# Rework of the early rotation pipeline in the second attention mixer: work shared between the Pool and Vector engines, and the value tiles turned inside the same loop

A Trainium2 kernel in raw Bass, reviewed for correctness before it was run.

## The reference

~~~python
import math
import jax, jax.numpy as jnp
from jax import lax
import numpy as np
D_MODEL = 1024
BATCH = 1
SEQ = 1024
DEPTH = 2
DEC_BATCH = 8
DEC_SEQ = 1
PAST_LEN = 4096
PAGE_SIZE = 128
HEAD_DIM = 64
ROT_DIM = HEAD_DIM // 4
ROPE_THETA = 500000.0
DILATED_GROUPS = ((128, 1), (512, 4), (2048, 16))
N_GROUPS_A = len(DILATED_GROUPS)
N_HEADS_A = D_MODEL // HEAD_DIM
N_HEADS_B = D_MODEL // HEAD_DIM
N_KV_HEADS_B = 2
GQA_B = N_HEADS_B // N_KV_HEADS_B
WINDOW_B = 128
BLOCK_B = 128
D_FF = 2816
CONV_W = 3
N_MIXERS = 2
N_LAYERS_A = (DEPTH + 1) // 2
N_LAYERS_B = DEPTH // 2
ALPHA = (2.0 * DEPTH) ** 0.25
BETA = (8.0 * DEPTH) ** -0.25
LN_EPS = 1e-5
NEG_INF = -1e30
SCALE = 1.0 / math.sqrt(HEAD_DIM)
kernel_name = "hybrid_dilated_swa_sink_convffn_step"
def rope(x, pos):
    half = ROT_DIM // 2
    inv_freq = ROPE_THETA ** (-jnp.arange(half, dtype=jnp.float32) * 2.0 / ROT_DIM)
    ang = pos.astype(jnp.float32)[:, None] * inv_freq[None, :]
    ang = ang.reshape((ang.shape[0],) + (1,) * (x.ndim - 3) + (half,))
    cos, sin = jnp.cos(ang), jnp.sin(ang)
    x1, x2, rest = x[..., :half], x[..., half:ROT_DIM], x[..., ROT_DIM:]
    return jnp.concatenate([(x1 * cos - x2 * sin).astype(x.dtype),
                            (x2 * cos + x1 * sin).astype(x.dtype), rest], axis=-1)
def layer_norm(x, g, b):
    xf = x.astype(jnp.float32)
    mu = xf.mean(-1, keepdims=True)
    var = jnp.square(xf - mu).mean(-1, keepdims=True)
    return ((xf - mu) * lax.rsqrt(var + LN_EPS) * g + b).astype(x.dtype)
def band_pair(xb):
    prev = jnp.concatenate([jnp.zeros_like(xb[:, :1]), xb[:, :-1]], axis=1)
    return jnp.concatenate([prev, xb], axis=2)
def masked_softmax_lse(s, mask):
    s = jnp.where(mask, s, NEG_INF)
    m = s.max(axis=-1, keepdims=True)
    e = jnp.exp(s - m)
    den = e.sum(axis=-1, keepdims=True)
    return e / den, (m + jnp.log(den))[..., 0]
def sink_softmax(s, mask, sinks):
    sink = sinks.astype(jnp.float32).reshape((1, N_KV_HEADS_B, GQA_B) + (1,) * (s.ndim - 3))
    s = jnp.where(mask, s, NEG_INF)
    m = jnp.maximum(s.max(axis=-1, keepdims=True), sink)
    e = jnp.exp(s - m)
    return e / (e.sum(axis=-1, keepdims=True) + jnp.exp(sink - m))
def merge_by_denominator(outs, lses):
    o = jnp.stack(outs)
    w = jax.nn.softmax(jnp.stack(lses), axis=0)
    return jnp.sum(w[..., None] * o, axis=0)
def a_project(x, pos, w_qkv):
    B, T, _ = x.shape
    qkv = (x @ w_qkv).reshape(B, T, N_GROUPS_A, 3, N_HEADS_A, HEAD_DIM)
    return rope(qkv[:, :, :, 0], pos), rope(qkv[:, :, :, 1], pos), qkv[:, :, :, 2]
def dilated_band_attention(q, k, v, win, dil):
    B, S, H, Dh = q.shape
    band = win // dil
    L = S // dil
    nb = -(-L // band)
    Lp = nb * band
    def to_classes(t):
        t = t.reshape(B, L, dil, H, Dh).transpose(0, 2, 1, 3, 4).reshape(B * dil, L, H, Dh)
        return jnp.pad(t, ((0, 0), (0, Lp - L), (0, 0), (0, 0))).reshape(B * dil, nb, band, H, Dh)
    qb = to_classes(q)
    kk = band_pair(to_classes(k))
    vv = band_pair(to_classes(v))
    s = jnp.einsum('nbqhd,nbphd->nhbqp', qb, kk).astype(jnp.float32) * SCALE
    i = jnp.arange(band)[:, None]
    p = jnp.arange(2 * band)[None, :]
    dist = band + i - p
    blk = jnp.arange(nb)[:, None, None]
    mask = (dist >= 0) & (dist <= band) & ((blk > 0) | (p >= band))
    probs, lse = masked_softmax_lse(s, mask)
    o = jnp.einsum('nhbqp,nbphd->nbqhd', probs, vv)
    o = o.reshape(B, dil, Lp, H, Dh)[:, :, :L].transpose(0, 2, 1, 3, 4).reshape(B, S, H, Dh)
    lse = lse.transpose(0, 2, 3, 1).reshape(B, dil, Lp, H)[:, :, :L].transpose(0, 2, 1, 3).reshape(B, S, H)
    return o, lse
def mixer_a_prompt(x, pos, w_qkv, w_o):
    B, S, _ = x.shape
    q, k, v = a_project(x, pos, w_qkv)
    outs, lses, states = [], [], []
    for g, (win, dil) in enumerate(DILATED_GROUPS):
        o, lse = dilated_band_attention(q[:, :, g], k[:, :, g], v[:, :, g], win, dil)
        outs.append(o)
        lses.append(lse)
        keep = min(win, S)
        states.append(jnp.stack([k[:, S - keep:, g], v[:, S - keep:, g]], axis=1))
    y = merge_by_denominator(outs, lses).astype(x.dtype).reshape(B, S, N_HEADS_A * HEAD_DIM) @ w_o
    return y, states
def mixer_a_sample(x, pos, bufs, w_qkv, w_o):
    B, T, _ = x.shape
    q, k, v = a_project(x, pos, w_qkv)
    outs, lses, states = [], [], []
    for g, (win, dil) in enumerate(DILATED_GROUPS):
        buf = bufs[g]
        L = buf.shape[2]
        new_st = jnp.concatenate([buf[:, :, T:], jnp.stack([k[:, :, g], v[:, :, g]], axis=1)], axis=2)
        idx = L + jnp.arange(T)[:, None] - dil * jnp.arange(win // dil + 1)[None, :]
        valid = idx >= 0
        in_head = (idx < T)[None, None, :, :, None, None]
        g_head = buf[:, :, jnp.clip(idx, 0, T - 1)]
        g_tail = new_st[:, :, jnp.clip(idx - T, 0, L - 1)]
        kvg = jnp.where(in_head, g_head, g_tail)
        s = jnp.einsum('bthd,btkhd->bhtk', q[:, :, g], kvg[:, 0]).astype(jnp.float32) * SCALE
        probs, lse = masked_softmax_lse(s, valid[None, None])
        outs.append(jnp.einsum('bhtk,btkhd->bthd', probs, kvg[:, 1]))
        lses.append(lse.transpose(0, 2, 1))
        states.append(new_st)
    y = merge_by_denominator(outs, lses).astype(x.dtype).reshape(B, T, N_HEADS_A * HEAD_DIM) @ w_o
    return y, states
def b_project(x, pos, w_qkv, b_qkv):
    B, T, _ = x.shape
    qkv = x @ w_qkv + b_qkv
    nq = N_HEADS_B * HEAD_DIM
    nkv = N_KV_HEADS_B * HEAD_DIM
    q = rope(qkv[..., :nq].reshape(B, T, N_KV_HEADS_B, GQA_B, HEAD_DIM), pos)
    k = rope(qkv[..., nq:nq + nkv].reshape(B, T, N_KV_HEADS_B, HEAD_DIM), pos)
    v = qkv[..., nq + nkv:].reshape(B, T, N_KV_HEADS_B, HEAD_DIM)
    return q, k, v
def mixer_b_prompt(x, pos, w_qkv, b_qkv, sinks, w_o, b_o):
    B, S, _ = x.shape
    q, k, v = b_project(x, pos, w_qkv, b_qkv)
    nb = S // BLOCK_B
    qb = q.reshape(B, nb, BLOCK_B, N_KV_HEADS_B, GQA_B, HEAD_DIM)
    kk = band_pair(k.reshape(B, nb, BLOCK_B, N_KV_HEADS_B, HEAD_DIM))
    vv = band_pair(v.reshape(B, nb, BLOCK_B, N_KV_HEADS_B, HEAD_DIM))
    s = jnp.einsum('bnqhgd,bnphd->bhgnqp', qb, kk).astype(jnp.float32) * SCALE
    i = jnp.arange(BLOCK_B)[:, None]
    p = jnp.arange(2 * BLOCK_B)[None, :]
    dist = BLOCK_B + i - p
    blk = jnp.arange(nb)[:, None, None]
    mask = (dist >= 0) & (dist < WINDOW_B) & ((blk > 0) | (p >= BLOCK_B))
    probs = sink_softmax(s, mask, sinks)
    o = jnp.einsum('bhgnqp,bnphd->bnqhgd', probs, vv).astype(x.dtype).reshape(B, S, N_HEADS_B * HEAD_DIM)
    keep = min(WINDOW_B, S)
    return o @ w_o + b_o, jnp.stack([k[:, S - keep:], v[:, S - keep:]], axis=1)
def mixer_b_sample(x, pos, buf, w_qkv, b_qkv, sinks, w_o, b_o):
    B, T, _ = x.shape
    q, k, v = b_project(x, pos, w_qkv, b_qkv)
    L = buf.shape[2]
    kf = jnp.concatenate([buf[:, 0], k], axis=1)
    vf = jnp.concatenate([buf[:, 1], v], axis=1)
    s = jnp.einsum('bthgd,brhd->bhgtr', q, kf).astype(jnp.float32) * SCALE
    dist = L + jnp.arange(T)[:, None] - jnp.arange(L + T)[None, :]
    mask = (dist >= 0) & (dist < WINDOW_B)
    probs = sink_softmax(s, mask, sinks)
    o = jnp.einsum('bhgtr,brhd->bthgd', probs, vf).astype(x.dtype).reshape(B, T, N_HEADS_B * HEAD_DIM)
    return o @ w_o + b_o, jnp.stack([kf[:, T:], vf[:, T:]], axis=1)
def conv_ffn(x, prev, w_up, conv_w, conv_b, w_down):
    T = x.shape[1]
    gu = x @ w_up
    g, u = gu[..., :D_FF], gu[..., D_FF:]
    gfull = jnp.concatenate([prev.astype(g.dtype), g], axis=1)
    gc = conv_b + sum(conv_w[j] * gfull[:, j:j + T] for j in range(CONV_W))
    return (jax.nn.silu(gc) * u) @ w_down, gfull[:, T:]
def setup_inputs(seed: int = 0) -> dict:
    key = jax.random.key(seed)
    ks = jax.random.split(key, 24)
    f32 = jnp.float32
    def nrm(k, shape, scale):
        return jax.random.normal(k, shape, f32) * scale
    x_prompt = nrm(ks[0], (BATCH, SEQ, D_MODEL), 1.0)
    x_sample = nrm(ks[1], (DEC_BATCH, DEC_SEQ, D_MODEL), 1.0)
    cache_a1 = nrm(ks[2], (N_LAYERS_A, DEC_BATCH, 2, min(DILATED_GROUPS[0][0], PAST_LEN), N_HEADS_A, HEAD_DIM), 1.0)
    cache_a2 = nrm(ks[3], (N_LAYERS_A, DEC_BATCH, 2, min(DILATED_GROUPS[1][0], PAST_LEN), N_HEADS_A, HEAD_DIM), 1.0)
    cache_a3 = nrm(ks[4], (N_LAYERS_A, DEC_BATCH, 2, min(DILATED_GROUPS[2][0], PAST_LEN), N_HEADS_A, HEAD_DIM), 1.0)
    cache_b = nrm(ks[5], (N_LAYERS_B, DEC_BATCH, 2, min(WINDOW_B, PAST_LEN), N_KV_HEADS_B, HEAD_DIM), 1.0)
    state_ffn = nrm(ks[6], (DEPTH, DEC_BATCH, CONV_W - 1, D_FF), 1.0)
    wa = nrm(ks[7], (N_LAYERS_A, D_MODEL, N_GROUPS_A, 3, N_HEADS_A * HEAD_DIM), D_MODEL ** -0.5)
    w_qkv_a = (wa * jnp.array([1.0, 1.0, BETA], f32)[:, None]).reshape(N_LAYERS_A, D_MODEL, -1)
    w_o_a = nrm(ks[8], (N_LAYERS_A, N_HEADS_A * HEAD_DIM, D_MODEL), (N_HEADS_A * HEAD_DIM) ** -0.5 * BETA)
    col_scale_b = jnp.concatenate([jnp.ones(((N_HEADS_B + N_KV_HEADS_B) * HEAD_DIM,), f32),
                                   jnp.full((N_KV_HEADS_B * HEAD_DIM,), BETA, f32)])
    w_qkv_b = nrm(ks[9], (N_LAYERS_B, D_MODEL, (N_HEADS_B + 2 * N_KV_HEADS_B) * HEAD_DIM), D_MODEL ** -0.5) * col_scale_b
    b_qkv_b = nrm(ks[10], (N_LAYERS_B, (N_HEADS_B + 2 * N_KV_HEADS_B) * HEAD_DIM), 0.02)
    sinks_b = nrm(ks[11], (N_LAYERS_B, N_HEADS_B), 0.5)
    w_o_b = nrm(ks[12], (N_LAYERS_B, N_HEADS_B * HEAD_DIM, D_MODEL), (N_HEADS_B * HEAD_DIM) ** -0.5 * BETA)
    b_o_b = nrm(ks[13], (N_LAYERS_B, D_MODEL), 0.02)
    w_up = nrm(ks[14], (DEPTH, D_MODEL, 2 * D_FF), D_MODEL ** -0.5)
    conv_w = nrm(ks[15], (DEPTH, CONV_W, D_FF), 0.5)
    conv_b = nrm(ks[16], (DEPTH, D_FF), 0.02)
    w_down = nrm(ks[17], (DEPTH, D_FF, D_MODEL), D_FF ** -0.5 * BETA)
    ln_g = 1.0 + nrm(ks[18], (DEPTH, 2, D_MODEL), 0.02)
    ln_b = nrm(ks[19], (DEPTH, 2, D_MODEL), 0.02)
    return {"x_prompt": x_prompt, "x_sample": x_sample,
            "cache_a1": cache_a1, "cache_a2": cache_a2, "cache_a3": cache_a3,
            "cache_b": cache_b, "state_ffn": state_ffn,
            "w_qkv_a": w_qkv_a, "w_o_a": w_o_a,
            "w_qkv_b": w_qkv_b, "b_qkv_b": b_qkv_b, "sinks_b": sinks_b, "w_o_b": w_o_b, "b_o_b": b_o_b,
            "w_up": w_up, "conv_w": conv_w, "conv_b": conv_b, "w_down": w_down,
            "ln_g": ln_g, "ln_b": ln_b}
def reference(x_prompt, x_sample, cache_a1, cache_a2, cache_a3, cache_b, state_ffn,
              w_qkv_a, w_o_a, w_qkv_b, b_qkv_b, sinks_b, w_o_b, b_o_b,
              w_up, conv_w, conv_b, w_down, ln_g, ln_b):
    caches_a = (cache_a1, cache_a2, cache_a3)
    pos_p = jnp.arange(x_prompt.shape[1], dtype=jnp.int32)
    pos_s = PAST_LEN + jnp.arange(x_sample.shape[1], dtype=jnp.int32)
    xp, xs = x_prompt, x_sample
    new_a_p = [[] for _ in range(N_GROUPS_A)]
    new_a_s = [[] for _ in range(N_GROUPS_A)]
    new_b_p, new_b_s, new_f_p, new_f_s = [], [], [], []
    for i in range(DEPTH):
        j = i // N_MIXERS
        if i % N_MIXERS == 0:
            hp, st_p = mixer_a_prompt(xp, pos_p, w_qkv_a[j], w_o_a[j])
            hs, st_s = mixer_a_sample(xs, pos_s, [c[j] for c in caches_a], w_qkv_a[j], w_o_a[j])
            for g in range(N_GROUPS_A):
                new_a_p[g].append(st_p[g])
                new_a_s[g].append(st_s[g])
        else:
            hp, st_p = mixer_b_prompt(xp, pos_p, w_qkv_b[j], b_qkv_b[j], sinks_b[j], w_o_b[j], b_o_b[j])
            hs, st_s = mixer_b_sample(xs, pos_s, cache_b[j], w_qkv_b[j], b_qkv_b[j], sinks_b[j], w_o_b[j], b_o_b[j])
            new_b_p.append(st_p)
            new_b_s.append(st_s)
        xp = layer_norm(ALPHA * xp + hp, ln_g[i, 0], ln_b[i, 0])
        xs = layer_norm(ALPHA * xs + hs, ln_g[i, 0], ln_b[i, 0])
        zeros_prev = jnp.zeros((xp.shape[0], CONV_W - 1, D_FF), xp.dtype)
        fp, sp = conv_ffn(xp, zeros_prev, w_up[i], conv_w[i], conv_b[i], w_down[i])
        fs, ss = conv_ffn(xs, state_ffn[i], w_up[i], conv_w[i], conv_b[i], w_down[i])
        new_f_p.append(sp)
        new_f_s.append(ss)
        xp = layer_norm(ALPHA * xp + fp, ln_g[i, 1], ln_b[i, 1])
        xs = layer_norm(ALPHA * xs + fs, ln_g[i, 1], ln_b[i, 1])
    return (xp, xs,
            jnp.stack(new_a_p[0]), jnp.stack(new_a_s[0]),
            jnp.stack(new_a_p[1]), jnp.stack(new_a_s[1]),
            jnp.stack(new_a_p[2]), jnp.stack(new_a_s[2]),
            jnp.stack(new_b_p), jnp.stack(new_b_s),
            jnp.stack(new_f_p), jnp.stack(new_f_s))
_drawn_inputs = setup_inputs
def setup_inputs(seed=0):
    import zlib
    import numpy as np
    out = dict(_drawn_inputs(seed))
    spreads = {}
    factors = {'sinks_b': 25.268, 'b_o_b': 3.823, 'conv_b': 8.0}
    for name, (base, spread) in spreads.items():
        noise = np.random.default_rng([zlib.crc32(name.encode()), seed]).standard_normal(out[name].shape)
        drawn = base * np.exp(spread * noise) if base else spread * noise
        out[name] = __import__('jax').numpy.asarray(drawn.astype(out[name].dtype))
    for name, factor in factors.items():
        out[name] = (out[name] * factor).astype(out[name].dtype)
    return out
~~~

## The kernel before

This version passed the check below.

Parts that the change does not touch are left out, as marked.

~~~python
import math
from contextlib import ExitStack
import numpy as np
import concourse.bass as bass
from concourse import mybir
F32 = mybir.dt.float32
F32R = mybir.dt.float32r
ALU = mybir.AluOpType
ACT = mybir.ActivationFunctionType
AX_X = mybir.AxisListType.X
P = 128
D = 1024
SEQ = 1024
NS = 8
T = SEQ + NS
PAST = 4096
HD = 64
NH = D // HD
ROT = HD // 4
THETA = 500000.0
GROUPS = ((128, 1), (512, 4), (2048, 16))
NG = len(GROUPS)
DIL = [d for _, d in GROUPS]
NKV_B = 2
GQA_B = NH // NKV_B
DFF = 2816
ALPHA = (2.0 * 2) ** 0.25
LN_EPS = 1e-5
SCALE = 1.0 / math.sqrt(HD)
BIG = 1e30
KT = D // P
PAIRS = NH // 2
QT = SEQ // P
FT = DFF // P
CHUNKS = ((0, 352), (352, 352), (704, T - 704))
NCH = len(CHUNKS)
CW = 352
KEYS = 128
# ... lines 39 to 48 left out
def semaphore(nc, name, sems):
    sems.append(nc.alloc_semaphore(name))
# ... lines 51 to 83 left out
SUPER = QT // 2
CHUNKS_AT = ((0, 1, 2), (3, 4), (5, 6), (7, 8))
SPLIT_AT = {0: 1, 1: 2, 3: 3}
TURNED_AT = ((0,), (1, 2), (3, 4), (5,))
# ... lines 88 to 95 left out
def mixer_a(nc, x_hi, x_lo, dram, s_roll):
    ctx = ExitStack()
    sems = []
    with ctx:
        def sb(name, shape, dt=F32):
            return ctx.enter_context(nc.sbuf_tensor("a_" + name, shape, dt))
        def ps(name):
            return ctx.enter_context(nc.psum_tensor("a_" + name, [P, 512], F32))
        def sem(name):
            return semaphore(nc, "a_" + name, sems)
# ... lines 106 to 134 left out
        with ExitStack() as lent:
            def sb_lent(name, shape):
                return lent.enter_context(nc.sbuf_tensor("a_" + name, shape, F32R))
# ... lines 138 to 163 left out
        RD = len(ring)
# ... lines 165 to 184 left out
        NI = PAIRS * NG
        NB = NI * 3
        NU = NI * SUPER
# ... lines 188 to 310 left out
        def _(act):
            def split_w(b):
                act.wait_ge(w_in[b % 2], 16 * (b // 2 + 1))
                need(act, s_gemm, 3 * (b - 1))
                act.copy(w_hi[:, b % 2], raw[:, b % 2]).then_inc(s_whi, 1)
            split_w(0)
            for i in range(KT):
                act.wait_ge(x_in[i], 16)
                act.copy(x_hi[:, i, :], o[:, (i % 6) // NG, i % NG, :]).then_inc(s_xhi, 1)
            def copy_stats(q):
                need(act, s_sttr, q)
                need(act, s_stout, 16 * (q - 1))
                act.copy(stT[:, :], x_bank[0:96, 0:P]).then_inc(s_stcp, 1)
            def weigh(q):
                need(act, s_dd, q)
# ... lines 326 to 348 left out
            def high_probs(u):
                need(act, s_pv, 2 * u)
                for j in range(2):
                    c0 = 2 * first_key(u, j)
                    need(act, s_ptr, 2 * u + j + 1)
                    act.copy(pt_hi[:, j, c0:], pt_bank[j][:, c0:]).then_inc(s_pthi, 1)
            def high_v(u, i, s):
                need(act, s_vtr, 2 * i + s + 1)
                need(act, s_pv, 2 * (u - 1))
                act.copy(v_hi[:, 4 * s:4 * s + 4, :].rearrange("p a b -> p (a b)"), x_bank[:, :]).then_inc(s_vhi, 1)
            def high_turned(i1, r):
                g1 = i1 % NG
# ... lines 361 to 366 left out
                act.copy(class_tiles(kq_hi[i1 % 2][:, r // 3, :], g1)[:, :, a:b],
                         class_major(qp[:, r % 2, 0:n], g1)).then_inc(s_kqhi, 1)
            def evacuate(i1, c):
                g1 = i1 % NG
# ... lines 371 to 379 left out
                if c < 3:
                    act.copy(ev[:, c % 2, 0:width], bank[:, 0:width]).then_inc(s_evac, 1)
                elif c < 6:
                    act.mul(ev[:, c % 2, 0:width], bank[:, 0:width], -SCALE).then_inc(s_evac, 1)
                else:
                    n = min(width, SEQ - off)
                    if n < width:
                        act.copy(vt[:, SEQ:T], bank[:, n:width])
                    a, b = off // DIL[g1], (off + n) // DIL[g1]
                    act.copy(class_tiles(vt[:, 0:SEQ], g1)[:, :, a:b], class_major(bank[:, 0:n], g1)).then_inc(s_evac, 1)
            def body(u, i, s):
                q, g = pair_group(i)
# ... lines 392 to 422 left out
            for half in range(2):
                for g in range(NG):
                    act.wait_ge(s_dtr, half * NG + g + 1)
                    act.copy(pts[:, half, g, :], (pv_bank, gb[0])[(half * NG + g) % 2][:, 0:P]).then_inc(s_dpts, 1)
            weigh(PAIRS)
            store_merged(act, PAIRS - 1)
        @block.gpsimd
        def _(pool):
# ... lines 431 to 433 left out
            def turn(i1, r):
# ... lines 435 to 440 left out
                pool.tensor_tensor(qp[:, r % 2, 0:width], ev[:, r % 2, 0:width], cos[:, off:off + width],
                                   ALU.mult).then_inc(s_t2, 1)
                need(pool, s_t1, k + 1)
                need(pool, s_t2, k + 1)
                pool.tensor_tensor(qp[:, r % 2, 0:width], rot[:, 0:width], qp[:, r % 2, 0:width],
                                   ALU.add).then_inc(s_qp, 1)
                need(pool, s_kqhi, k + 1)
                need(pool, s_qp, k + 1)
                a, b = off // DIL[g1], (off + n) // DIL[g1]
                hi = class_tiles(kq_hi[i1 % 2][:, r // 3, :], g1)[:, :, a:b]
                lo = class_tiles(kq_lo[i1 % 2][:, r // 3, :], g1)[:, :, a:b]
                pool.tensor_tensor(lo, class_major(qp[:, r % 2, 0:n], g1), f32(hi), ALU.subtract).then_inc(s_kqlo, 1)
            pool.memset(vt[HD:P, 0:QT * P], 0.0).then_inc(s_zero, 1)
            pool.wait_ge(s_zero, 1)
# ... lines 455 to 465 left out
            pool.memset(qbd[2], 0.0).then_inc(s_qz, 1)
            pool.wait_ge(s_t2, 6 * NI)
            pool.memset(qbd[0], 0.0).then_inc(s_qz, 1)
            pool.wait_ge(s_t1, 6 * NI)
            pool.memset(qbd[1], 0.0).then_inc(s_qz, 1)
            pool.wait_ge(s_kqhi, 6 * NI)
# ... lines 472 to 477 left out
            last.then_inc(s_qbd, 1)
            pool.wait_ge(s_qp, 6 * NI)
            for dst, name in ((sel_h, "sel_h"), (sel_b, "sel_b"), (own, "own")):
                pool.dma_start(dst, dram[name]).then_inc(s_dcon, 16)
# ... lines 482 to 486 left out
        def _(dve):
# ... lines 488 to 560 left out
            def low_v(i, s):
                need(dve, s_vhi, 2 * i + s + 1)
                dve.tensor_tensor(v_lo[:, 4 * s:4 * s + 4, :].rearrange("p a b -> p (a b)"), x_bank[:, :],
                                  f32(v_hi[:, 4 * s:4 * s + 4, :].rearrange("p a b -> p (a b)")),
                                  ALU.subtract).then_inc(s_vlo, 1)
            def turn(i1, r):
                k = 6 * i1 + r
                off, width = CHUNKS[r % 3]
                need(dve, s_evac, 9 * i1 + r + 1)
                need(dve, s_qp, k)
                dve.stream_shuffle(rot[:, 0:width], ev[:, r % 2, 0:width], mask=swap).then_inc(s_shuf, 1)
                need(dve, s_shuf, k + 1)
                dve.tensor_tensor(rot[:, 0:width], rot[:, 0:width], sin[:, off:off + width], ALU.mult).then_inc(s_t1, 1)
            def body(u, i, s):
                q, g = pair_group(i)
# ... lines 576 to 598 left out
            def clear_keys():
                dve.wait_ge(s_evac, 9 * NI)
                for half in range(2):
                    dve.memset(key_bank[half][:, 0:NG * kc], 0.0).then_inc(s_gz, 1)
# ... lines 603 to 656 left out
        def _(pe):
# ... lines 658 to 709 left out
            def transpose_v(i, s):
# ... lines 711 to 719 left out
                for k in range(4):
                    last = pe.transpose(x_bank[:, k * P:(k + 1) * P], vt[:, (4 * s + k) * P:(4 * s + k + 1) * P], ident[:, :])
                last.then_inc(s_vtr, 1)
            def chunk(i1, c):
                off, width = CHUNKS[c % 3]
                n, par = 9 * i1 + c, (3 * i1 + c // 3) % 2
                if c % 3 == 0:
                    need(pe, s_wlo, 3 * i1 + c // 3 + 1)
                need(pe, s_evac, n - 1)
                for kt in range(KT):
                    if n == 0:
# ... lines 731 to 829 left out
UP_BLOCKS = 2 * FT
DOWN_PIECES = (8, 8, 6)
FFN_BLOCKS = UP_BLOCKS + KT * len(DOWN_PIECES)
N_BLOCKS = NCH * (KT + FFN_BLOCKS)
N_STAGES = 2 * NCH
RING = 3
AHEAD = (0, 3, 2)
MEAN_AT, VAR_AT = (0, 0, 4), (1, 0, 4)
RES_LAG = (0, 0, 2, 0, 0, 0)
ROWS_AT = NCH * KT + UP_BLOCKS + 4
# ... lines 840 to 851 left out
NORM = [("mean", 0, 0), ("center", 0, 0), ("square", 0, 0)]
NORM += [x for k in (1, 2, 3) for x in (("center", k, k), ("square", k, k), ("add", k, k + 1))]
NORM += [("fold", 0, 5), ("var", 0, 6), ("dev", 0, 6), ("inverse", 0, 6)]
NORM += [x for k in range(4) for x in (("scale", k, 7 + k), ("high", k, 7 + k), ("affine", k, 8 + k), ("low", k, 9 + k))]
NORM.sort(key=lambda x: x[2])
LAST = [("mean", 0)] + [(x, k) for x in ("center", "square") for k in range(4)] + [("add", k) for k in (1, 2, 3)]
LAST += [("fold", 0), ("var", 0), ("dev", 0), ("inverse", 0)] + [(x, k) for x in ("scale", "high", "affine", "low") for k in range(4)]
def norm_block(stage, what, at):
    end = stage_end(stage)
# ... lines 861 to 872 left out
def mixer_b_constants(zb):
    views, at = {}, 0
    flat = zb[:, :, :].rearrange("p m c -> p (m c)")
    for name, size in (("cos", T), ("sin", T), ("mask", 2 * P), ("ident", P), ("nsink", NH), ("bias", 3 + PAIRS)):
        views[name] = flat[:, at:at + size]
        at += size
    return views
def trunk(nc, x_hi, x_lo, banks, ring, zb, dram, layer):
# ... lines 881 to 885 left out
    with ctx:
        def sb(name, shape, dt=F32):
            return ctx.enter_context(nc.sbuf_tensor(f"t{layer}_" + name, shape, dt))
        def sem(name):
            return semaphore(nc, f"t{layer}_" + name, sems)
# ... lines 891 to 962 left out
        def _(sp):
# ... lines 964 to 1003 left out
            if not final:
                views = mixer_b_constants(zb)
                sp.wait_ge(s_blk, N_BLOCKS)
                for part, name in (("cos", "cos"), ("sin", "sin"), ("mask", "mask_b"), ("ident", "ident"), ("bias", "bias_b")):
                    sp.dma_start(views[part], dram[name]).then_inc(s_next, 16)
                sp.dma_start(views["nsink"], dram["sinks"].partition_broadcast(P)).then_inc(s_next, 16)
# ... lines 1010 to 1022 left out
        def _(act):
            def split(b):
                cols = slice(0, pieces(b) * P)
                act.wait_ge(w_in[b % RING], 16 * (b // RING + 1))
                need(act, s_blk, b - RING + 1)
                act.copy(w_hi[:, b % RING, cols], raw[:, b % RING, cols]).then_inc(s_whi, 1)
            def split_o(c, q):
                src, hi, _ = o_part(c, q)
                act.wait_ge(o_in[q], 16 * (c + 1))
                act.copy(hi, src).then_inc(s_ohi, 1)
            def add_bias(b, c, m):
                n = CHUNKS[c][1]
# ... lines 1035 to 1041 left out
            def high_h(c, m):
                n = CHUNKS[c][1]
                act.wait_ge(s_mul, unit(c, m) + 1)
                act.copy(h_hi[:, m, 0:n], acc[:, unit(c, m) % 3, 0:n]).then_inc(s_hhi, 1)
            def gate_rows(b, c, m):
                n = CHUNKS[c][1]
                act.wait_ge(s_blk, b)
                need(act, s_conv, unit(c, m) - 1)
                need(act, s_save, unit(c, m) - 1)
                act.copy(gbuf[:, m % 2, 2:2 + n], g_bank[m % 2][:, 0:n]).then_inc(s_gev, 1)
            def squares(stage, k):
                n, zz = CHUNKS[stage % NCH][1], z[stage % 2]
# ... lines 1054 to 1197 left out
        def _(dve):
# ... lines 1199 to 1283 left out
            def norm(stage, what, k):
# ... lines 1285 to 1292 left out
                if what == "scale":
                    scale(stage, k)
                if what == "low" and not stored(stage):
                    low_x(stage, k)
            def sample_rows():
# ... lines 1298 to 1416 left out
def mixer_b(nc, x_hi, x_lo, banks, ring, zb, dram):
    ctx = ExitStack()
    sems = []
    with ctx:
        def sb(name, shape, dt=F32):
            return ctx.enter_context(nc.sbuf_tensor("b_" + name, shape, dt))
        def sem(name):
            return semaphore(nc, "b_" + name, sems)
        raw, w_hi, w_lo = ring
        views = mixer_b_constants(zb)
        cos, sin, mask, ident, nsink, bias = (views[name] for name in ("cos", "sin", "mask", "ident", "nsink", "bias"))
        k_hi = sb("k_hi", [P, NKV_B, SEQ], F32R)
        k_lo = sb("k_lo", [P, NKV_B, SEQ], F32R)
# ... lines 1430 to 1433 left out
        vt = sb("vt", [P, T])
        vraw = sb("vraw", [P, 4, NKV_B, HD])
        ev = sb("ev", [P, 2, CW])
        rot = sb("rot", [P, CW])
        t2 = sb("t2", [P, CW])
        qp = sb("qp", [P, 2, CW])
        sp = sb("sp", [P, 3, 2, 2, 2 * P])
        pt_hi, pt_lo = ([sb(name, [P, 2, 4 * P], F32R), w[:, 2, :].rearrange("p (i k) -> p i k", i=2)]
# ... lines 1442 to 1466 left out
        kd = raw[:, 0:2, :].rearrange("p v (b k) -> p v b k", b=NS)
        flat = vraw[:, :, :, :].rearrange("p a b c -> p (a b c)")
        om, pts = (flat[:, 256 * k:256 * k + 256].rearrange("p (h c) -> p h c", h=2) for k in range(2))
        kc = KEYS + 1
        gb = banks[6:8]
        gemm_bank = gb[0]
        s_bank, pt_bank, v_bank = banks[0:2], banks[2:4], banks[4:6]
        pv_bank = v_bank[0]
        s_prep, s_vt = sem("prep"), sem("vt")
        w_in = [sem("w_in0"), sem("w_in1")]
        s_whi, s_wlo, s_gemm, s_evac = (sem(x) for x in ("whi", "wlo", "gemm", "evac"))
        s_shuf, s_t1, s_t2, s_qp, s_rhi, s_rlo = (sem(x) for x in ("shuf", "t1", "t2", "qp", "rhi", "rlo"))
        r_out = [sem("r_out0"), sem("r_out1")]
        s_vout, s_vtr, s_vev, s_vhi, s_vlo = (sem(x) for x in ("vout", "vtr", "vev", "vhi", "vlo"))
        (s_scores, s_masked, s_min, s_shift, s_probs, s_es, s_den, s_rden, s_normed, s_ptr, s_pthi, s_ptlo, s_pv,
         s_oev) = (sem(x) for x in ("scores", "masked", "min", "shift", "probs", "es", "den", "rden",
                                            "normed", "ptr", "pthi", "ptlo", "pv", "oev"))
        o_out = [sem("o_out0"), sem("o_out1")]
        (s_dcon, s_dk, s_dvs, s_dz, s_dkey, s_dmin, s_dexp, s_des, s_dstep, s_dnorm, s_dtr, s_dpts, s_dn, s_dval, s_dom,
         s_dfin, s_dot) = (sem("d_" + x) for x in ("con", "k", "vs", "z", "key", "min", "exp", "es", "step", "norm", "tr", "pts",
                                                   "dn", "val", "om", "fin", "ot"))
        NBLK = 3 + PAIRS
        PER = QT // 2
        NSTEP = PAIRS * PER
        K0, Q0, V, K1 = range(4)
        WEIGHTS = AHEAD + (1,) + tuple(range(4, NBLK))
        FIRST = ((V, 2), (K0, 2), (Q0, 2), (K1, 0), (K1, 1), (K1, 2))
        LEAD = len(FIRST)
        TURNS = [(K0, 0), (Q0, 0), (K0, 1), (Q0, 1), (K0, 2), (Q0, 2)] + [(b, ch) for b in range(K1, NBLK) for ch in range(3)]
        HELD = (0, 2, 1, 3)
        READY = (2, 4, 6, 6)
        PART = 3 * 3 * KT // PER
        def slot(b):
            return b if b < 3 else (b - 3) % 2
        def is_key(r):
            return TURNS[r][0] in (K0, K1)
        def pair_of(r):
            b = TURNS[r][0]
            return 0 if b == Q0 else b - 3
        def tokens(r):
            off, width = CHUNKS[TURNS[r][1]]
            return off, width, min(width, SEQ - off)
        def place(r, keys, queries):
            off, width, n = tokens(r)
            return keys[:, int(TURNS[r][0] == K1), off:off + n] if is_key(r) else queries[:, pair_of(r) % 2, off:off + n]
        def stores_before(r):
            return len([x for x in range(r % 2, r, 2) if is_key(x)])
        def first_key(s, i):
            return P if s % PER == 0 and i == 0 else 0
        def projected(s):
            n, j = divmod(s, PER)
            return LEAD + 3 * n + j - 1 if 0 <= s and j > 0 and n + 1 < PAIRS else None
        def rotated(s):
            c = projected(s - 1)
            return None if c is None else c + 3
        def lowered(s):
            c = projected(s - 2)
            return None if c is None else c + 3
        def steps(body):
            for s in range(NSTEP + 3):
                body(s)
        ctx.callback(clear, nc, sems)
        block = ctx.enter_context(nc.Block())
        @block.sync
        def _(sp_e):
# ... lines 1532 to 1534 left out
            def store(r):
                off, width, n = tokens(r)
                need(sp_e, s_qp, r + 1)
                rows = slice(HD, 2 * HD) if TURNS[r][0] == K1 else slice(0, HD)
                sp_e.dma_start(dram["kT_b"][rows, off:off + width], qp[0:HD, r % 2, 0:width]).then_inc(r_out[r % 2], 16)
            def store_o(n):
                need(sp_e, s_oev, PER * (n + 1))
# ... lines 1542 to 1576 left out
            for i in range(2):
                sp_e.wait_ge(o_out[i], 16 * PAIRS // 2)
                sp_e.wait_ge(r_out[i], 16 * len([r for r in range(i, len(TURNS), 2) if is_key(r)]))
            sp_e.wait_ge(s_dot, 17)
        @block.scalar
        def _(act):
            def split(b):
                act.wait_ge(w_in[slot(b)], 16 * ((b - 3) // 2 + 1))
                act.wait_ge(s_gemm, b - 1 if b < 5 else 3 * (b - 3))
                act.copy(w_hi[:, slot(b)], raw[:, slot(b)]).then_inc(s_whi, 1)
            def evacuate_v(ch):
                off, width = CHUNKS[ch]
                if ch == 2:
                    act.wait_ge(s_gemm, 1)
                src = (v_bank + gb)[ch]
                act.activation(vt[:, off:off + width], src[:, 0:width], ACT.Identity, bias=bias[:, 2:3]).then_inc(s_vt, 1)
            def evacuate(r):
                off, width, n = tokens(r)
                b = WEIGHTS[TURNS[r][0]]
                src = banks[HELD[r]] if r < 4 else gb[(r - 3) % 2]
                if r > 3:
                    need(act, s_gemm, r - 2)
                need(act, s_qp, r - 1)
                act.activation(ev[:, r % 2, 0:width], src[:, 0:width], ACT.Identity, bias=bias[:, b:b + 1],
                               scale=1.0 if is_key(r) else -SCALE).then_inc(s_evac, 1)
            def high(r):
                off, width, n = tokens(r)
                need(act, s_qp, r + 1)
                if n < width and is_key(r):
                    act.copy(kown[:, int(TURNS[r][0] == K1), :], qp[:, r % 2, n:width])
                elif n < width:
                    m = pair_of(r)
                    act.wait_ge(s_dz, 2)
                    for h in range(2):
                        rows = slice(HD * h, HD * h + HD)
                        act.copy(qbd[rows, :, 2 * m // GQA_B, 2 * m + h], qp[rows, r % 2, n:width])
                act.copy(place(r, k_hi, q_hi), qp[:, r % 2, 0:n]).then_inc(s_rhi, 1)
            def high_probs(s):
                for i in range(2):
                    c0 = 2 * first_key(s, i)
                    need(act, s_ptr, 2 * s + i + 1)
                    need(act, s_pv, 2 * s - 2)
                    act.copy(pt_hi[s % 2][:, i, c0:], pt_bank[i][:, c0:]).then_inc(s_pthi, 1)
            def evacuate_o(s):
                n, j = divmod(s, PER)
                need(act, s_pv, 2 * s + 2)
                if j == 0:
                    need(act, o_out[n % 2], 16 * (n // 2))
                for h in range(2):
                    rows = slice(64 * h, 64 * h + 64)
                    last = act.copy(o[rows, n % 2, 2 * j * P:2 * (j + 1) * P].rearrange("p (i q) -> p i q", i=2),
                                    pv_bank[rows, :].rearrange("p (i x q) -> p i x q", i=2, x=2)[:, :, h, :])
                last.then_inc(s_oev, 1)
            def exponentials(s):
                need(act, s_min, s + 1)
                for i in range(2):
                    w0 = first_key(s, i)
                    for h in range(2):
                        act.activation(sp[:, s % 3, i, h, w0:], sp[:, s % 3, i, h, w0:], ACT.Exp,
                                       bias=nm[:, s % 3, i, h:h + 1], scale=-1.0,
                                       accum_out=den[:, s % 3, i, h:h + 1]).then_inc(s_probs, 1)
                need(act, s_shift, s + 1)
                act.activation(es[:, s % 3], ts[:, s % 3], ACT.Exp).then_inc(s_es, 1)
            act.wait_ge(s_prep, 1)
            evacuate(0)
            evacuate(1)
            evacuate_v(0)
            evacuate_v(1)
            for r in range(7):
                high(r)
                evacuate(r + 2)
                if r == 0:
                    evacuate_v(2)
                if r == 1:
                    split(3)
                if r == 2:
                    split(4)
            for u in range(2):
                act.wait_ge(s_vtr, u + 1)
                need(act, s_vlo, 2 * u)
                act.copy(vraw[:, :, :, :].rearrange("p a b c -> p (a b c)"), v_bank[u][:, :]).then_inc(s_vev, 1)
            for r in (7, 8):
                high(r)
            def body(s):
                n, j = divmod(s, PER)
                if 0 <= s - 2 < NSTEP:
                    high_probs(s - 2)
                if 0 <= s - 3:
                    evacuate_o(s - 3)
                if lowered(s) is not None:
                    high(lowered(s))
                if s < NSTEP:
                    exponentials(s)
                    if j == 1 and n + 5 < NBLK:
                        split(n + 5)
                if projected(s) is not None:
                    evacuate(projected(s) + 3)
                if s == NSTEP - 2:
                    act.wait_ge(s_dmin, 1)
                    for half in range(2):
                        act.activation(probs[:, half, 1:], gemm_bank[:, half * kc + 1:(half + 1) * kc], ACT.Exp, scale=-1.0,
                                       bias=nmx[:, half:half + 1], accum_out=dden[:, half:half + 1]).then_inc(s_dexp, 1)
                    act.activation(des, dts, ACT.Exp).then_inc(s_des, 1)
                if s == NSTEP:
                    act.wait_ge(s_dtr, 1)
                    act.copy(pts, gemm_bank[:, 0:2 * P].rearrange("p (h c) -> p h c", h=2)).then_inc(s_dpts, 1)
            steps(body)
        @block.gpsimd
        def _(pool):
            def split(b):
                need(pool, s_whi, b - 2)
                need(pool, s_wlo, b - 3)
                pool.tensor_tensor(w_lo[:, slot(b)], raw[:, slot(b)], f32(w_hi[:, slot(b)]), ALU.subtract).then_inc(s_wlo, 1)
            def rotate(r):
                off, width, n = tokens(r)
                need(pool, s_evac, r + 1)
                pool.tensor_tensor(t2[:, 0:width], ev[:, r % 2, 0:width], cos[:, off:off + width],
                                   ALU.mult).then_inc(s_t2, 1)
                need(pool, s_t1, r + 1)
                need(pool, s_t2, r + 1)
                need(pool, s_rhi, r - 1)
                need(pool, r_out[r % 2], 16 * stores_before(r))
                pool.tensor_tensor(qp[:, r % 2, 0:width], rot[:, 0:width], t2[:, 0:width], ALU.add).then_inc(s_qp, 1)
            def low(r):
                off, width, n = tokens(r)
                need(pool, s_rhi, r + 1)
                need(pool, s_qp, r + 1)
                pool.tensor_tensor(place(r, k_lo, q_lo), qp[:, r % 2, 0:n], f32(place(r, k_hi, q_hi)),
                                   ALU.subtract).then_inc(s_rlo, 1)
            pool.memset(probs[:, :, :], 0.0).then_inc(s_dz, 1)
            pool.memset(qbd[:, :, :, :], 0.0).then_inc(s_dz, 1)
            for r in range(7):
                rotate(r)
                low(r)
            for u in range(2):
                need(pool, s_vev, u + 1)
                for kv in range(NKV_B):
                    src = vraw[:, :, kv, :].unsqueeze(2).broadcast_to((P, 4, 2, HD))
                    hi, lo = v_hi[:, kv, 4 * u:4 * u + 4], v_lo[:, kv, 4 * u:4 * u + 4]
                    pool.tensor_copy(hi, src).then_inc(s_vhi, 1)
                    need(pool, s_vhi, 2 * u + kv + 1)
                    pool.tensor_tensor(lo, src, f32(hi), ALU.subtract).then_inc(s_vlo, 1)
            for r in (7, 8):
                rotate(r)
                low(r)
            def body(s):
                if lowered(s) is not None:
                    low(lowered(s))
                if rotated(s) is not None:
                    rotate(rotated(s))
                n, j = divmod(s, PER)
                if s < NSTEP and j == 1 and n + 5 < NBLK:
                    split(n + 5)
            steps(body)
        @block.vector
        def _(dve):
            swap = [i ^ (ROT // 2) if i < ROT else i for i in range(32)]
            def split(b):
                need(dve, s_whi, b - 2)
                dve.tensor_tensor(w_lo[:, slot(b)], raw[:, slot(b)], f32(w_hi[:, slot(b)]), ALU.subtract).then_inc(s_wlo, 1)
            def rotate(r):
                off, width, n = tokens(r)
                need(dve, s_evac, r + 1)
                need(dve, s_qp, r)
                dve.stream_shuffle(rot[:, 0:width], ev[:, r % 2, 0:width], mask=swap).then_inc(s_shuf, 1)
                need(dve, s_shuf, r + 1)
                dve.tensor_tensor(rot[:, 0:width], rot[:, 0:width], sin[:, off:off + width], ALU.mult).then_inc(s_t1, 1)
            def mask_scores(s):
                n, j = divmod(s, PER)
                need(dve, s_ptr, 2 * (s - 2))
                for i in range(2):
                    w0 = first_key(s, i)
                    for h in range(2):
                        need(dve, s_scores, 4 * s + 3 + h)
                        dve.tensor_tensor_reduce(out=sp[:, s % 3, i, h, w0:],
                                                 in0=s_bank[h][:, 2 * P * i + w0:2 * P * (i + 1)],
                                                 in1=mask[:, w0:], scale=1.0, scalar=3.0e38, op0=ALU.add, op1=ALU.min,
                                                 accum_out=nm0[:, s % 3, i, h:h + 1]).then_inc(s_masked, 1)
                need(dve, s_masked, 4 * s + 4)
                sink = nsink[:, 2 * n:2 * n + 2].unsqueeze(1).broadcast_to((P, 2, 2))
                dve.tensor_tensor(nm[:, s % 3], nm0[:, s % 3], sink, ALU.min).then_inc(s_min, 1)
                need(dve, s_min, s + 1)
                dve.tensor_tensor(ts[:, s % 3], nm[:, s % 3], sink, ALU.subtract).then_inc(s_shift, 1)
            def invert(s):
                need(dve, s_probs, 4 * s + 4)
                need(dve, s_es, s + 1)
                dve.tensor_tensor(den[:, s % 3], den[:, s % 3], es[:, s % 3], ALU.add).then_inc(s_den, 1)
                need(dve, s_den, s + 1)
                dve.reciprocal(rden[:, s % 3], den[:, s % 3]).then_inc(s_rden, 1)
                need(dve, s_rden, s + 1)
                for i in range(2):
                    w0 = first_key(s, i)
                    for h in range(2):
                        dve.tensor_scalar(sp[:, s % 3, i, h, w0:], sp[:, s % 3, i, h, w0:],
                                          rden[:, s % 3, i, h:h + 1], None, ALU.mult).then_inc(s_normed, 1)
            def low_probs(s):
                for i in range(2):
                    c0 = 2 * first_key(s, i)
                    need(dve, s_pthi, 2 * s + i + 1)
                    dve.tensor_tensor(pt_lo[s % 2][:, i, c0:], pt_bank[i][:, c0:], f32(pt_hi[s % 2][:, i, c0:]),
                                      ALU.subtract).then_inc(s_ptlo, 1)
            dve.tensor_scalar(nsink[:, :], nsink[:, :], -1.0, None, ALU.mult)
            dve.tensor_scalar(bias[:, 3:], bias[:, 3:], -SCALE, None, ALU.mult).then_inc(s_prep, 1)
            for r in range(9):
                rotate(r)
                if r == 2:
                    split(3)
                if r == 3:
                    split(4)
            nd = [0]
            def ordered(ins):
                nd[0] += 1
                ins.then_inc(s_dstep, 1)
                dve.wait_ge(s_dstep, nd[0])
            def smallest():
                dve.wait_ge(s_dcon, 16 * 6)
                dve.wait_ge(s_dkey, 1)
                scores = gemm_bank[:, 0:2 * kc].rearrange("p (h c) -> p h c", h=2)[:, :, 1:]
                dve.tensor_scalar(dts, sink[:, 0:1].broadcast_to((P, 2)), -1.0, None, ALU.mult)
                ordered(dve.tensor_reduce(nmx, scores, op=ALU.min, axis=AX_X))
                ordered(dve.tensor_tensor(nmx, nmx, dts, ALU.min))
                dve.tensor_tensor(dts, nmx, sink[:, 0:1].broadcast_to((P, 2)), ALU.add).then_inc(s_dmin, 1)
            def normalise():
                dve.wait_ge(s_dexp, 2)
                dve.wait_ge(s_des, 1)
                ordered(dve.tensor_tensor(dden, dden, des, ALU.add))
                ordered(dve.reciprocal(dden, dden))
                dve.wait_ge(s_dz, 2)
                for half in range(2):
                    last = dve.tensor_scalar(probs[:, half, :], probs[:, half, :], dden[:, half:half + 1], None, ALU.mult)
                last.then_inc(s_dnorm, 1)
                dve.wait_ge(s_dnorm, 1)
                for half in range(2):
                    last = dve.tensor_scalar(dn[:, half], own[:, :, :], probs[:, half, KEYS:kc], None, ALU.mult)
                last.then_inc(s_dn, 1)
            def own_heads():
# ... lines 1813 to 1833 left out
            def body(s):
# ... lines 1835 to 1841 left out
                if rotated(s) is not None:
                    rotate(rotated(s))
                if s == NSTEP - 2:
                    smallest()
# ... lines 1846 to 1852 left out
        def _(pe):
            def chunk(c):
# ... lines 1855 to 1860 left out
                if c > 2:
                    need(pe, s_evac, c + 2)
                for kt in range(KT):
                    cols = slice(kt * P, (kt + 1) * P)
# ... lines 1865 to 1867 left out
            def part(n, j):
                for k in range(PART * j, PART * (j + 1)):
# ... lines 1870 to 1873 left out
                    if r == 0:
                        need(pe, s_evac, c + 2)
                    cols = slice(kt * P, (kt + 1) * P)
                    last = pe.matmul(gb[c % 2][:, 0:width], (w_lo if which == 2 else w_hi)[:, slot(b), cols],
# ... lines 1878 to 1881 left out
            def scores(s):
# ... lines 1883 to 1885 left out
                if s == 0:
                    pe.wait_ge(s_evac, 4)
                need(pe, s_masked, 4 * s)
                for i in range(2):
# ... lines 1890 to 1906 left out
            def weigh_values(s):
# ... lines 1908 to 1910 left out
                if s == 0:
                    need(pe, s_vlo, 4)
                    need(pe, s_vev, 1)
                for i in range(2):
                    need(pe, s_ptlo, 2 * s + i + 1)
# ... lines 1916 to 1924 left out
            def key_products():
                pe.wait_ge(s_rhi, 3 * (2 + PAIRS))
                pe.wait_ge(s_evac, len(TURNS))
                pe.wait_ge(s_dk, 16 * 4)
                for half in range(2):
# ... lines 1930 to 1965 left out
            for u in range(2):
                for i in range(4):
                    j = 4 * u + i
                    last = pe.transpose(v_bank[u][:, i * P:(i + 1) * P], vt[:, j * P:(j + 1) * P], ident[:, :])
                last.then_inc(s_vtr, 1)
            for c in (4, 5):
                chunk(c)
# ... lines 1973 to 2006 left out
ROLLS = 4 * (4 * (8 + 3)) + 2
def build(nc, dram):
    x_hi = nc.alloc_sbuf_tensor("x_hi", [P, KT, T], F32R)
    x_lo = nc.alloc_sbuf_tensor("x_lo", [P, KT, T], F32R)
    s_roll = nc.alloc_semaphore("rolled")
    mixer_a(nc, x_hi, x_lo, dram, s_roll)
    banks = [nc.alloc_psum_tensor(f"bank{i}", [P, 512], F32) for i in range(8)]
    ring = [nc.alloc_sbuf_tensor(name, [P, RING, KT * P], dt) for name, dt in (("raw", F32), ("w_hi", F32R), ("w_lo", F32R))]
    zb = nc.alloc_sbuf_tensor("zb", [P, KT, CW], F32)
# ... lines 2016 to 2024 left out
def shape_constants():
# ... lines 2026 to 2028 left out
    ang = (pos[:, None] * inv[None, :]).astype(f)
    c, s = np.cos(ang).astype(f).T, np.sin(ang).astype(f).T
    cos, sin = np.ones((P, T), f), np.zeros((P, T), f)
    half = ROT // 2
    for h in (0, HD):
        cos[h:h + half], cos[h + half:h + ROT] = c, c
        sin[h:h + half], sin[h + half:h + ROT] = -s, s
    i, q = np.arange(P)[:, None], np.arange(P)[None, :]
    big = f(BIG)
    cur = np.where(q <= i, f(0), big)
    out = dict(
        cos=cos, sin=sin, ident=np.eye(P, dtype=f),
        mask_a=np.concatenate([np.where(q >= i, f(0), big), cur], 1).astype(f),
        mask_b=np.concatenate([np.where(q > i, f(0), big), cur], 1).astype(f),
# ... lines 2043 to 2064 left out
def lay_out(x_prompt, x_sample, cache_a1, cache_a2, cache_a3, cache_b, state_ffn, w_qkv_a, w_o_a, w_qkv_b,
# ... lines 2066 to 2082 left out
    ins["sink_rows"] = np.tile(np.pad(sinks_b[0], (0, 32 - NH)), 4)[:, None]
# ... lines 2084 to 2096 left out
OUTPUTS = {
# ... lines 2098 to 2100 left out
SCRATCH = {"st_scr": (96, P), "o_scr": (D, T)}
def kernel(**inputs):
# ... lines 2103 to 2106 left out
    dram = {k: nc.dram_tensor(k, v.shape, F32, kind="ExternalInput").ap() for k, v in ins.items()}
    dram.update({k: nc.dram_tensor(k, s, F32, kind="ExternalOutput").ap() for k, s in OUTPUTS.items()})
    dram.update({k: nc.dram_tensor(k, s, F32, kind="Internal").ap() for k, s in SCRATCH.items()})
# ... lines 2110 to 2128 left out
~~~

## The change

The first nine rotary turns of mixer B load the Pool engine most, because Pool does the cosine product, the final sum and the low-half split for each turn. The change gives the final sum of those turns to the Vector engine. Pool writes the cosine product straight into `qp`, one turn ahead of the low split, and the Vector engine adds the sine part in place. The two value-tile evacuations and their high/low splits move into the loop after turns 5 and 6, so that they overlap the remaining turns.

~~~diff
--- before.py
+++ after.py
@@ -1494,8 +1494,10 @@
         LEAD = len(FIRST)
         TURNS = [(K0, 0), (Q0, 0), (K0, 1), (Q0, 1), (K0, 2), (Q0, 2)] + [(b, ch) for b in range(K1, NBLK) for ch in range(3)]
         HELD = (0, 2, 1, 3)
         READY = (2, 4, 6, 6)
+        EARLY = 9
+        TURNED_AFTER = (5, 6)
         PART = 3 * 3 * KT // PER
         def slot(b):
             return b if b < 3 else (b - 3) % 2
         def is_key(r):
@@ -1650,12 +1652,13 @@
                 if r == 1:
                     split(3)
                 if r == 2:
                     split(4)
-            for u in range(2):
-                act.wait_ge(s_vtr, u + 1)
-                need(act, s_vlo, 2 * u)
-                act.copy(vraw[:, :, :, :].rearrange("p a b c -> p (a b c)"), v_bank[u][:, :]).then_inc(s_vev, 1)
+                if r in TURNED_AFTER:
+                    u = TURNED_AFTER.index(r)
+                    act.wait_ge(s_vtr, u + 1)
+                    need(act, s_vlo, 2 * u)
+                    act.copy(vraw[:, :, :, :].rearrange("p a b c -> p (a b c)"), v_bank[u][:, :]).then_inc(s_vev, 1)
             for r in (7, 8):
                 high(r)
             def body(s):
                 n, j = divmod(s, PER)
@@ -1696,30 +1699,38 @@
                 need(pool, s_t2, r + 1)
                 need(pool, s_rhi, r - 1)
                 need(pool, r_out[r % 2], 16 * stores_before(r))
                 pool.tensor_tensor(qp[:, r % 2, 0:width], rot[:, 0:width], t2[:, 0:width], ALU.add).then_inc(s_qp, 1)
+            def cosine(r):
+                off, width, n = tokens(r)
+                need(pool, s_evac, r + 1)
+                need(pool, s_rhi, r - 1)
+                need(pool, r_out[r % 2], 16 * stores_before(r))
+                pool.tensor_tensor(qp[:, r % 2, 0:width], ev[:, r % 2, 0:width], cos[:, off:off + width],
+                                   ALU.mult).then_inc(s_t2, 1)
             def low(r):
                 off, width, n = tokens(r)
                 need(pool, s_rhi, r + 1)
                 need(pool, s_qp, r + 1)
                 pool.tensor_tensor(place(r, k_lo, q_lo), qp[:, r % 2, 0:n], f32(place(r, k_hi, q_hi)),
                                    ALU.subtract).then_inc(s_rlo, 1)
             pool.memset(probs[:, :, :], 0.0).then_inc(s_dz, 1)
             pool.memset(qbd[:, :, :, :], 0.0).then_inc(s_dz, 1)
-            for r in range(7):
-                rotate(r)
-                low(r)
-            for u in range(2):
+            def turned_values(u):
                 need(pool, s_vev, u + 1)
                 for kv in range(NKV_B):
                     src = vraw[:, :, kv, :].unsqueeze(2).broadcast_to((P, 4, 2, HD))
                     hi, lo = v_hi[:, kv, 4 * u:4 * u + 4], v_lo[:, kv, 4 * u:4 * u + 4]
                     pool.tensor_copy(hi, src).then_inc(s_vhi, 1)
                     need(pool, s_vhi, 2 * u + kv + 1)
                     pool.tensor_tensor(lo, src, f32(hi), ALU.subtract).then_inc(s_vlo, 1)
-            for r in (7, 8):
-                rotate(r)
+            cosine(0)
+            for r in range(EARLY):
+                if r + 1 < EARLY:
+                    cosine(r + 1)
                 low(r)
+                if r in TURNED_AFTER:
+                    turned_values(TURNED_AFTER.index(r))
             def body(s):
                 if lowered(s) is not None:
                     low(lowered(s))
                 if rotated(s) is not None:
@@ -1776,10 +1787,14 @@
                     dve.tensor_tensor(pt_lo[s % 2][:, i, c0:], pt_bank[i][:, c0:], f32(pt_hi[s % 2][:, i, c0:]),
                                       ALU.subtract).then_inc(s_ptlo, 1)
             dve.tensor_scalar(nsink[:, :], nsink[:, :], -1.0, None, ALU.mult)
             dve.tensor_scalar(bias[:, 3:], bias[:, 3:], -SCALE, None, ALU.mult).then_inc(s_prep, 1)
-            for r in range(9):
+            for r in range(EARLY):
                 rotate(r)
+                need(dve, s_t1, r + 1)
+                need(dve, s_t2, r + 1)
+                width = tokens(r)[1]
+                dve.tensor_tensor(qp[:, r % 2, 0:width], rot[:, 0:width], qp[:, r % 2, 0:width], ALU.add).then_inc(s_qp, 1)
                 if r == 2:
                     split(3)
                 if r == 3:
                     split(4)
~~~

## The check

The check is the build for the chip, then a run in the instruction-level simulator with its race detector on. The run must end, and the outputs must be finite and agree with the reference within bounds. The ways it can end:

A. it passes
B. a data race: two accesses to the same memory (SBUF, PSUM or DRAM) that nothing orders, a PSUM bank conflict among them
C. a semaphore race: a wait that different increments can meet, or an increment or clear that is not ordered with a wait and can change what the wait sees
D. deadlock or hang: instructions wait on each other for ever, whether the build finds the cycle, the simulator stops, or the run times out
E. NaN or inf turns up in an output or on the way
F. wrong values: finite, but they differ from the reference by more than the check allows
G. a read of memory that was never written or still holds another tile's data, or an access out of bounds
H. the build refuses the kernel: no space, an operand or instruction that the hardware rules do not allow, or a check of the builder such as low-precision accumulation
I. the chip stops the program with an error

## The review, before the run

**`qp` write chain.** `cosine(r)` on Pool writes `qp[:, r % 2]` and raises `s_t2`. The Vector engine waits for `s_t1` and `s_t2` at r+1, adds in place and raises `s_qp`. ACT `high`, Pool `low` and the SP `store` all wait for `s_qp` r+1. Both read-after-write edges are covered, including the Vector engine's own edge on `rot`.

**Reuse of `qp`, two turns later.** `cosine(r)` waits for `s_rhi` r-1, which covers `high(r-2)`, and for `r_out[r % 2]` at `16 * stores_before(r)`, which covers the stores. Another reader is `low(r-2)` on Pool itself.

The Pool order is cosine 0, cosine 1, low 0, cosine 2, low 1, and so on. For turns 2 to 6 `low(r-2)` therefore stands directly before `cosine(r)`, and no wait on `s_rlo` separates them. In the old order, Pool's own `s_t2` and `s_qp` waits stood between the two.

This is a write after a read on one in-order engine. Both instructions use the same partitions, so each Q7 core finishes its own share first. The Trainium skill's GPSIMD Engine Reference warns of reads of partitions that a different core wrote, which is not this case. The overwrite is safe unless the race detector demands a semaphore even for a same-engine write after read.

The Vector engine's add(r) over the same bytes follows `s_t2` r+1, which Pool raises after `low(r-2)`.

**`ev`.** `evacuate(r)` waits for `s_qp` r-1. Add(r-2) came after `s_t1` and `s_t2` r-1, so both readers of the buffer have finished. Safe.

**`rot`.** The shuffle of turn r waits for `s_qp` r, now the Vector engine's own add. Turn 9 waits for `s_qp` 9. Safe.

**`s_qp` from two engines.** The Vector engine raises 1 to 9 and Pool raises 10 onward. Pool's tenth follows `s_t1` 10, which the Vector engine raises only after waiting for `s_qp` 9. The increments are ordered. `s_t1`, `s_t2`, `s_rhi` and `s_rlo` still rise once per turn.

**Deadlock, turns 5 to 8.**
- ACT runs high 5, evacuate 7, value copy 0, high 6, evacuate 8, value copy 1, high 7, high 8.
- Pool runs cosine 6, low 5, values 0, cosine 7, low 6, values 1, cosine 8, low 7, low 8.
- Evacuate 7 needs `s_gemm` 5. PE issues the value transposes before `for c in (4, 5)`, so `s_vtr` is already 2.
- High 6 needs add 6, hence cosine 6, which Pool issues before values 0.
- Value copy 1 needs `s_vlo` 2 from values 0, which needs only `s_vev` 1.
- Cosine 7 needs `s_evac` 8 and `s_rhi` 6, both met before value copy 1.
- Cosine 8 needs `s_evac` 9 and `s_rhi` 7, met by evacuate 8 and high 6. It also needs four even stores, the last being store 6 after `s_qp` 7.

No cycle appears.

**Weight splits.** The Vector engine's `split(3)` now follows add 2, hence cosine 2, hence store 0. A cycle would need SP to wait for `s_wlo` 1 before issuing store 0. The SP order is not shown, but such an order is unlikely because split 5 is first used at step 1. `split(4)` needs `s_whi` 2, which ACT reaches at r == 2 after add 2 and `s_gemm` 3.

**`vraw` and the value banks.** ACT's second copy waits for `s_vlo` 2. PE reuses the bank only after `s_vlo` 4 and `s_vev` 1. The counts are unchanged at 2, 4 and 4.

**Later turns.** `body` still uses the old Pool `rotate`, and `t2` is first written at turn 9. Rotate 9 against low 7 is separated by Pool's own `s_t2` 10 wait.

**Shapes and numerics.** Widths are 352, 352 and 328. The products and the operand order of the sum are the same. No new storage is allocated, and every byte of `qp` and `ev` read in the first nine turns has been written by `cosine` or `evacuate`.

**Least trusted place.** The write by `cosine(r)` over the bytes read by the preceding `low(r-2)`.

A 0.69, B 0.18, C 0.03, D 0.06, E 0.01, F 0.01, G 0.01, H 0.01, I 0.00

Forecast: A

## The result

The version failed with a data race.

~~~text
RaceCondition: Single-core race (core 0)
WRITE(b_qp) without proper synchronization with prior op READ(b_qp) which is Pool instruction #945, but this WRITE is only synchronized with Pool instructions through #943.
Prior Instruction I-29163 :  PL TensorTensor wait:S[b_qp]>=1 out=[dt.float32r@b_k_lo_set:[[2048, 128], [1, 352]]] in=[dt.float32@b_qp_set:[[704, 128], [1, 352]], dt.float32@b_k_hi_set:[[2048, 128], [1, 352]]] op=AluOpType.subtract  update:S[b_rlo]++1
Current Instruction I-29167 :  PL TensorTensor wait:S[b_r_out0]>=16 out=[dt.float32@b_qp_set:[[704, 128], [1, 352]]] in=[dt.float32@b_ev_set:[[704, 128], [1, 352]], dt.float32@zb_set+352:[[2816, 128], [1, 352]]] op=AluOpType.mult  update:S[b_t2]++1
~~~

## The repair

A later version passed the same check. Against the failing version:

~~~diff
--- before.py
+++ after.py
@@ -1698,18 +1698,19 @@
                 need(pool, s_t1, r + 1)
                 need(pool, s_t2, r + 1)
                 need(pool, s_rhi, r - 1)
                 need(pool, r_out[r % 2], 16 * stores_before(r))
                 pool.tensor_tensor(qp[:, r % 2, 0:width], rot[:, 0:width], t2[:, 0:width], ALU.add).then_inc(s_qp, 1)
             def cosine(r):
                 off, width, n = tokens(r)
                 need(pool, s_evac, r + 1)
                 need(pool, s_rhi, r - 1)
+                need(pool, s_rlo, r - 1)
                 need(pool, r_out[r % 2], 16 * stores_before(r))
                 pool.tensor_tensor(qp[:, r % 2, 0:width], ev[:, r % 2, 0:width], cos[:, off:off + width],
                                    ALU.mult).then_inc(s_t2, 1)
             def low(r):
                 off, width, n = tokens(r)
                 need(pool, s_rhi, r + 1)
                 need(pool, s_qp, r + 1)
                 pool.tensor_tensor(place(r, k_lo, q_lo), qp[:, r % 2, 0:n], f32(place(r, k_hi, q_hi)),
                                    ALU.subtract).then_inc(s_rlo, 1)
~~~

## Why

**The two instructions.** The message names two Pool instructions on `b_qp`. The earlier is a subtract into `b_k_lo` that waits for `S[b_qp]>=1`, which is `need(pool, s_qp, r + 1)` at r = 0: `low(0)`, reading `qp[:, 0, 0:352]`.

The later is a multiply that reads the table at `zb_set+352` and waits for `S[b_r_out0]>=16`. Offset 352 is chunk 1. The key turn with an even number on chunk 1 that follows one store is turn 2, where `stores_before(2)` is 1. So it is `cosine(2)`, writing `qp[:, 0, 0:352]` again. This is a write after a read, both on Pool.

**What orders them.** The new loop gives Pool the order cosine 0, cosine 1, low 0, cosine 2. `cosine(2)` has three waits:
- `s_evac` 3 comes from `evacuate(2)`, which waited for `s_qp` 1.
- `s_rhi` 1 comes from `high(0)`, which waited for `s_qp` 1.
- `r_out[0]` 16 comes from `store(0)`, which waited for `s_qp` 1.

`s_qp` 1 is now the Vector engine's add of turn 0, which waited for `s_t2` 1, raised by `cosine(0)`. All three chains end at `cosine(0)`, two Pool compute instructions before `low(0)`. That agrees with "through #943" against #945 if the numbers count only such instructions, which is an inference. None of these chains passes through `s_rlo`, the only semaphore that `low(0)` raises. The detector did not take Pool's program order alone as an ordering here.

**How the change lost the edge.** In the old loop the Pool sum in `rotate(r)` wrote `qp` after `need(pool, s_t2, r + 1)`. Pool raises that count by an instruction issued after `low(r-2)` and `low(r-1)`. The wait was there to read `t2`, but it also proved the older reads finished. `cosine(r)` makes the `qp` write the first instruction of the turn, so `cosine` itself holds no wait on a Pool semaphore before it.

**Which trips.** By the code, turns 2 to 6 lack the edge. Cosine 7 and cosine 8 come after `turned_values`, whose own wait `need(pool, s_vhi, 2 * u + kv + 1)` follows low 5 and low 6. Only the report at turn 2 was seen; the other trips were not run apart.

**The repair.** Its one line, `need(pool, s_rlo, r - 1)`, is the whole cure. `low` raises `s_rlo` once per turn, so `low(r-2)` brings it to r-1; `cosine(2)` waits for 1. The wait cannot block for ever, because `low(r-2)` stands earlier in Pool's own queue. It waits for the completion of the very instruction that reads, so it establishes the order and does not merely hide the report. The repaired version passed.

**What needed no repair.** The move of the value tiles, `EARLY` and `TURNED_AFTER`, the Vector engine's add and its raising of `s_qp`, and the `s_rhi` and `r_out` waits all stand unchanged in the passing version. The add's write to `qp` is ordered after `low(r-2)`, because it waits for `s_t2` r+1 from `cosine(r)`.

**Not settled.** No run shows whether any stale or overwritten value ever appeared; the failure is a missing order, not a wrong output.

## On a chip

Probably only the checker objects, though no run on a chip is shown. The Trainium skill's GPSIMD Engine Reference says that each Q7 core serves its own 16 partitions of every instruction and starts the next one when its share of the last is finished, and both instructions here cover the same 128 partitions. That page's measured hazard is a read of partitions which another core wrote; it gives no measurement for a write after a read on the same core.

## The review in hindsight

The review found the exact place: it listed the Pool order, said that "no wait on `s_rlo` separates them", saw that the old own-engine waits had stood between, and named this write as least trusted. It still chose A, with B at 0.18.

The step that went wrong is "The overwrite is safe unless the race detector demands a semaphore even for a same-engine write after read." An argument about the Q7 cores was allowed to decide a check that is run by a race detector. That the detector accepts program order on one engine was assumed without support.

The code pointed the other way. The passing version had an own-engine wait before each of these `qp` writes, and Pool and Vector wait on their own semaphores in many places, as in `need(pool, s_vhi, 2 * u + kv + 1)` and `need(dve, s_shuf, r + 1)`. Those are mostly reads after writes, so they are strong hints rather than proof.

The review also used two standards. It closed turn 9 by "Pool's own `s_t2` 10 wait", but let `cosine(r)` pass with no such wait. Its conclusions on the other buffers and on deadlock agree with the pass of the repaired version, which differs by the one added wait.

## What to carry to other kernels

When a change moves a write to the front of a step, list every earlier reader of those bytes, readers on the same engine included, and find for each a wait that proves it finished, or an explicit drain. A wait meant for another buffer may have carried that order, so deleting a temporary tile can delete the edge with it. In the run shown, this race detector did not accept program order on the Pool engine as an ordering, even for a write after a read; follow each wait back and see which instruction of the engine it really proves finished.
